# A change to a kernel

A Trainium2 kernel in raw Bass. Each change is traced through the code before it is run; then its result is given, and at the end why.

## The inputs

From the reference program:

~~~python
D_MODEL = 1024
BATCH = 1
SEQ = 256
DEPTH = 2
N_MIXERS = 2
N_HEADS = 8
HEAD_DIM = D_MODEL // N_HEADS
DIFF_HALF = HEAD_DIM // 2
MOBA_BLOCK = 256
MOBA_TOPK = 3
Q_BLOCK = 128
D_FF = -(-8 * D_MODEL // (3 * 256)) * 256
N_BUCKETS = 32
MAX_EXACT = N_BUCKETS // 2
MAX_DISTANCE = 2048
N_MOBA_LAYERS = (DEPTH + 1) // 2
N_DIFF_LAYERS = DEPTH // 2
RMS_EPS = 1e-6
NEG_INF = -1e30
DEPTH_2 = 1
N_MIXERS_2 = 3
CONF_CONV_WIDTH = 31
POOL_WINDOWS = (2, 4, 8, 16)
POOL_GROUPS = len(POOL_WINDOWS)
POOL_GROUP_DIM = D_MODEL // POOL_GROUPS
SHORT_CONV_WIDTH = 3
FFN_CONV_WIDTH = 3
D_FF_2 = 2816
LN_EPS = 1e-5
N_A = (DEPTH_2 + N_MIXERS_2 - 1) // N_MIXERS_2
N_B = (DEPTH_2 + N_MIXERS_2 - 2) // N_MIXERS_2
N_C = (DEPTH_2 + N_MIXERS_2 - 3) // N_MIXERS_2
_drawn_inputs = setup_inputs
def setup_inputs(seed=0):
    out = dict(first_inputs(seed))
    for name, value in second_inputs(seed + 1).items():
        if name != "x":
            out[name + "_2"] = value
    return out
def setup_inputs(seed=0):
    import zlib
    import numpy as np
    out = dict(_drawn_inputs(seed))
    spreads = {}
    factors = {'mod_b_2': 2.814,
     'norm_pre_mix_2': 5.671,
     'norm_post_mix_2': 6.04,
     'norm_pre_ffn_2': 4.676,
     'norm_post_ffn_2': 6.213,
     'a_pw1_b_2': 8.0,
     'a_dw_b_2': 7.641,
     'a_ln_g_2': 5.156,
     'a_ln_b_2': 8.0,
     'a_pw2_b_2': 8.0,
     'f_dw_b_2': 8.0}
    for name, (base, spread) in spreads.items():
        noise = np.random.default_rng([zlib.crc32(name.encode()), seed]).standard_normal(out[name].shape)
        drawn = base * np.exp(spread * noise) if base else spread * noise
        out[name] = __import__('jax').numpy.asarray(drawn.astype(out[name].dtype))
    for name, factor in factors.items():
        out[name] = (out[name] * factor).astype(out[name].dtype)
    return out
~~~

## The kernel

This version passes the check below. Parts that the changes do not touch are left out, as marked.

~~~python
from contextlib import ExitStack
import concourse.bass as bass
from concourse import mybir
F32 = mybir.dt.float32
F32R = mybir.dt.float32r
ALU = mybir.AluOpType
ACT = mybir.ActivationFunctionType
AX = mybir.AxisListType
P = 128
S = 256
D = 1024
H = 8
# ... lines 13 to 25 left out
LAST = 5
# ... lines 27 to 37 left out
NI_A, NI_F, NI_C = H // 2, FT // 2, KT // 2
def build(nc, x, c, rel_bias, ada_w, ada_b, norm_g, moba_w_qkv, moba_w_o, diff_w_qkv, diff_w_o,
# ... lines 40 to 43 left out
    with ExitStack() as ctx:
# ... lines 45 to 63 left out
        mix = sb("mix", [P, 2692])
# ... lines 65 to 74 left out
        work = ctx.enter_context(nc.psum_tensor("work", [P, 4, 512], F32))
# ... lines 76 to 78 left out
        qk = mix[:, 0:512]
# ... lines 80 to 136 left out
        used = [sem(f"unit_multiplied{u}") for u in range(8)]
# ... lines 138 to 161 left out
        q_ev, k_ev, s_mm, sb_done, mx_done = sem("q_ev"), sem("k_ev"), sem("s_mm"), sem("sb_done"), sem("mx_done")
# ... lines 163 to 177 left out
        def need(eng, s, v):
            if not (isinstance(v, int) and v <= 0):
                eng.wait_ge(s, v)
        def sweep(eng, peel, n, s, body):
# ... lines 182 to 187 left out
            elif end > peel:
# ... lines 189 to 202 left out
        def _(sp):
            def load(u, n, src):
                need(sp, hi[u], n)
                need(sp, lo[u], n)
# ... lines 207 to 214 left out
            def unit(s, p, i, j):
# ... lines 216 to 218 left out
                elif s == 4:
# ... lines 220 to 226 left out
            def ada_rows(layer, b2, q):
                need(sp, gemv, 48 * layer + b2 * 4 + (q - 3))
                sp.dma_start(ada_raw[:, q % 4, :],
                             ada[layer][q * P:(q + 1) * P, bass.ds(b2 * HALF, D)]).then_inc(ada_ld[q % 4], 16)
            def first_block(b):
                for q in range(KT):
                    if b and q == 0:
                        sp.wait_ge(first_mm, 1)
                    elif b:
# ... lines 236 to 249 left out
            for s in range(LAST + 1):
                more = s < LAST
                if s in (0, 2):
                    def attention_loads(i, j):
                        if isinstance(i, int) and i == NI_A:
                            if more:
                                units(s + 1, (0, 1), 0, j)
                            unit(s, 3, i - 1, j)
                            if more:
# ... lines 259 to 272 left out
                elif s == 4:
# ... lines 274 to 276 left out
                    if more:
# ... lines 278 to 281 left out
                    if more:
                        units(5, (2,), 0, 0)
                        units(5, (2,), 0, 1)
                else:
                    def ffn_loads(i, j, odd=None):
# ... lines 287 to 289 left out
                        elif isinstance(i, int) and i <= 2:
# ... lines 291 to 301 left out
                        elif more:
# ... lines 303 to 312 left out
                    if more:
# ... lines 314 to 326 left out
        def _(pool):
# ... lines 328 to 335 left out
            def gains(layer):
                need(pool, x_ready, 4 * layer)
# ... lines 338 to 368 left out
            for s in range(LAST + 1):
# ... lines 370 to 377 left out
                elif s in (1, 3):
# ... lines 379 to 416 left out
        def _(pe):
            def col_product(dst, u, n, early=None, before=None):
# ... lines 419 to 428 left out
                mm.then_inc(used[u], 1)
            def first_pair(s, units, banks, n):
                for u in units:
                    pe.wait_ge(lo[u], n + 1)
                for k in range(KT):
                    ws = slice(k * P, (k + 1) * P)
                    for c, (u, bank) in enumerate(zip(units, banks)):
                        if c == 0 and (k % 2 == 0 or k == 1):
                            pe.wait_ge(hlo, h_parts_before(s) + (1, 2, 3, 0, 4, 0, 5)[k])
                        elif k == 0:
# ... lines 439 to 442 left out
                        if k == KT - 1:
                            mm.then_inc(used[u], 1)
            def row_tile(a_h, a_l, u, n, t, first=False, end=False):
# ... lines 446 to 448 left out
                if end:
                    for f in range(2):
# ... lines 451 to 453 left out
                        mm.then_inc(*((used[u], 1) if t and f else (y_done, 1)))
                else:
# ... lines 456 to 459 left out
                    if t == TT - 1:
                        mm.then_inc(used[u], 1)
# ... lines 462 to 497 left out
            def pre_norm(s):
                if s % 2:
                    pe.wait_ge(mod_ga_used, s // 2 + 1)
                need(pe, x_ready, 2 * s)
# ... lines 502 to 515 left out
            def first_sums(b):
                for n in range(KT):
                    if n == 0 and b:
                        pe.wait_ge(first_half, 1)
                    elif n == 0 or (b and n == KT // 2):
# ... lines 521 to 526 left out
                rows = PAR_ROWS[g]
                pe.transpose(par_bank[g], prow[0:rows, g, :], ident[0:rows, 0:rows]).then_inc(par_T, 1)
            pe.wait_ge(consts, 4)
            pe.wait_ge(c_loaded, 32)
            par_columns(0)
            pe.wait_ge(csil_ready, 1)
            pe.wait_ge(bias0_loaded, 16)
            pe.matmul(mod_bank[0][:, 0:2 * KT], bias0, ident[32:32 + 2 * KT, 32:32 + 2 * KT], start=True, stop=False)
            first_columns(0)
            pe.wait_ge(rel_loaded, 48)
            pe.matmul(Y[0:H, 0, 0:REL], relt[:], onehot, start=True, stop=True).then_inc(rel_mm, 1)
            pe.wait_ge(par_loaded, 16 * 16)
            for g in range(1, len(PAR_ROWS)):
                par_columns(g)
            pe.wait_ge(rel_row, 1)
            pe.wait_ge(cols_ready, 2)
            first_sums(0)
            first_columns(1)
            pre_norm(0)
            first_sums(1)
            def attention(s):
                hb, rb, nb, nb3 = HEADS[s], ROWS[s], USE[s][0], USE[s][3]
                def head_out_T(T, n):
                    pe.wait_ge(osn, (T - hb) * 2 + 2)
                    pe.wait_ge(v_ev, n)
                    for t in range(TT):
                        mm = pe.transpose(work[:, 1, S + t * P:S + (t + 1) * P], osc[:, t, :], ident[:])
                    mm.then_inc(oT_mm, 1)
                def probs_T(T, more=True):
                    pe.wait_ge(p_done, T * 2 + 2)
                    pe.wait_ge(q_ev, (T + 2 if more else T + 1))
                    for m in range(3):
                        mm = pe.transpose(work[:, 0, m * P:(m + 1) * P], pr[:, 0, m * P:(m + 1) * P], ident[:])
                    mm.then_inc(pT_mm, 1)
                def head_values(i, j):
                    pe.wait_ge(pT_ev, i * 2 + (hb + j + 1))
                    pe.wait_ge(v_ev, i + (hb // 2 + 1))
                    if s == 2:
                        need(pe, alo, i * 2 + (rb + j))
                    v0, v1 = (vv[:, t, j * P:(j + 1) * P] for t in range(TT))
                    if s == 0:
                        pe.matmul(work[:, 3, 0:P], v0, pT[:, 0:P], start=True, stop=True)
                        pe.matmul(work[:, 3, P:S], v0, pT[:, P:S], start=True, stop=False)
                        mm = pe.matmul(work[:, 3, P:S], v1, pT[:, S:3 * P], start=False, stop=True)
                    else:
                        pe.matmul(work[:, 1, 0:P], pT[:, 0:P], v0, start=True, stop=True)
                        pe.matmul(work[:, 1, P:S], pT[:, P:S], v0, start=True, stop=False)
                        mm = pe.matmul(work[:, 1, P:S], pT[:, S:3 * P], v1, start=False, stop=True)
                    mm.then_inc(pv_mm, 1)
                def scores(T):
                    pe.wait_ge(k_ev, T + 1)
                    if s == 0:
                        need(pe, sb_done, T)
                        pe.matmul(work[:, 2, 0:P], qk[:, 0:P], qk[:, S:S + P], start=True, stop=True)
                        mm = pe.matmul(work[:, 2, P:3 * P], qk[:, P:S], qk[:, S:2 * S], start=True, stop=True)
                    else:
                        need(pe, sb_done, (T - hb) * 2 + HEADS[2])
                        for g in range(2):
                            half = slice(g * 64, (g + 1) * 64)
                            pe.matmul(work[:, 2 + g, 0:P], qk[half, 0:P], qk[half, S:S + P],
                                      start=True, stop=True)
                            mm = pe.matmul(work[:, 2 + g, P:3 * P], qk[half, P:S], qk[half, S:2 * S],
                                           start=True, stop=True)
                    mm.then_inc(s_mm, 1)
                def values(T, n):
                    pe.wait_ge(lo[4], n + 1)
                    pe.wait_ge(lo[5], n + 1)
                    if s == 2:
                        need(pe, ocp, T - hb)
                    need(pe, v_ev, n - nb + hb // 2)
                    for t in range(TT):
                        ts = slice(t * P, (t + 1) * P)
                        for k in range(KT):
                            ws = slice(k * P, (k + 1) * P)
                            for m, (h, w) in enumerate(((h_hi, whi), (h_lo, whi), (h_hi, wlo))):
                                mm = pe.matmul(work[:, 1, t * S:(t + 1) * S], h[:, k, ts], w[:, 4:6, ws],
                                               start=(k == 0 and m == 0), stop=(k == KT - 1 and m == 2))
                    mm.then_inc(used[5], 1)
                def w_o(i, j, first=False, end=False, half_way=None):
                    pe.wait_ge(alo, i * 2 + (rb + j + 1))
                    row_product(a_hi[:, j, :], a_lo[:, j, :], 6 + j, i + nb3, first, end, half_way)
                lag = 2 if s == 0 else 3
                def w_o_quarter(i, j, first):
                    pe.wait_ge(alo, i * 2 + (rb + j + 1))
                    row_quarter(a_hi[:, j, :], a_lo[:, j, :], 6 + j, i + nb3, 0, first)
                def w_o_rest(i, j, first):
                    row_quarter(a_hi[:, j, :], a_lo[:, j, :], 6 + j, i + nb3, 1, first)
                    row_tile(a_hi[:, j, :], a_lo[:, j, :], 6 + j, i + nb3, 1, first)
                def step(i, j):
                    n = i * 2 + j
                    T = n + hb
                    need(pe, pT_ev, T - 1)
                    if s and n == 0:
                        first_pair(s, (0, 2), (0, 1), nb)
                    else:
                        col_product(work[:, 0, 0:S], j, i + nb, s if n == 0 else None, used[4] if j else None)
                        if s == 0:
                            need(pe, alo, T - 1)
                        else:
                            need(pe, sb_done, n * 2 + HEADS[2])
# ... lines 627 to 644 left out
                if s == 0:
                    probs_T(T - 1, more=False)
# ... lines 647 to 651 left out
                else:
                    w_o(NI_A - 2, 1)
                    head_out_T(T - 2, T // 2)
                    probs_T(T - 1, more=False)
# ... lines 656 to 710 left out
            def conformer():
                nb, fb = USE[4][0], STEPS[4]
                def conv(i, j, half_way=None):
                    T = i * 2 + j
                    pe.wait_ge(ulo, T + 1)
                    need(pe, conv_done, T - 1)
# ... lines 717 to 730 left out
                def step(i, j):
# ... lines 732 to 744 left out
                    elif not start:
# ... lines 746 to 748 left out
                def both(i, more):
# ... lines 750 to 795 left out
            for s in range(LAST + 1):
# ... lines 797 to 803 left out
                elif s == 4:
# ... lines 805 to 808 left out
        def _(act):
            def prep(u, n):
                act.wait_ge(ld[u], n * 16 + 16)
                need(act, used[u], n)
                act.activation(whi[:, u, :], raw[:, u, :], ACT.Copy).then_inc(hi[u], 1)
# ... lines 814 to 818 left out
                        act.wait_ge(x_loaded, 32)
                    else:
                        act.wait_ge(x_ready, 2 * (s - 1) + t + 1)
                    act.activation(xs_pad[:, t, :], xt_eps[:, t, :], ACT.Square, scale=D ** -0.5,
                                   accum_out=ssx[:, t:t + 1]).then_inc(ssx_done, 1)
            def params(dst, src, s):
                act.dma_start(dst, src).then_inc(s, 16)
            def rows(src):
                return src.rearrange("a (r p) -> (a r) p", p=P)
            params(prow[0:8, 0, :], rows(c), c_loaded)
            params(prow[8:16, 0, :], rows(c_2), c_loaded)
            for t in range(TT):
                params(xt[:, t, :], x[0, t * P:(t + 1) * P, :], x_loaded)
            params(bias0, rows(ada_b[0:1, 0:2 * D]), bias0_loaded)
            params(relt[:], rel_bias, rel_loaded)
            params(onehot, bucket_onehot, rel_loaded)
            params(relrow, causal_fill, rel_loaded)
            act.wait_ge(par_T, 1)
            act.activation(csil[:], par_bank[0], ACT.Silu).then_inc(csil_ready, 1)
            pre = [norm_g[0, 0:1], norm_g[0, 2:3], norm_g[1, 0:1], norm_g[1, 2:3], norm_pre_mix_2,
                   norm_pre_ffn_2, a_pw1_b_2, a_dw_b_2, a_ln_g_2, a_ln_b_2, diff_subln_g]
            at = 0
            for src in pre:
                r = src.shape[1] // P
                params(prow[at:at + r, 1, :], rows(src), par_loaded)
                at += r
            params(prow[0:4 * FT, 2, :], rows(f_dw_w_2[0, 0:2]), par_loaded)
            params(prow[0:2 * FT, 3, :], rows(f_dw_w_2[0, 2:3]), par_loaded)
            params(prow[2 * FT:4 * FT, 3, :], rows(f_dw_b_2), par_loaded)
            params(prow[0:16 * KT, 4, :], rows(a_dw_w_2[0, 0:16]), par_loaded)
            params(prow[0:15 * KT, 5, :], rows(a_dw_w_2[0, 16:CONV]), par_loaded)
            params(lam_in, bass.AP(diff_lambda.tensor, diff_lambda.offset, [[0, P], [1, 256]]), lam_loaded)
            pre_stats(0)
            for t in range(TT):
                act.wait_ge(rsx_done, t + 1)
                act.activation(xs[:, t, :], xt[:, t, :], ACT.Copy, scale=rsx[:, t:t + 1]).then_inc(xs_ready, 1)
            at = 0
            for bank, g0, g1 in ((1, 1, 4), (2, 4, 6)):
                n = sum(PAR_ROWS[g0:g1])
                act.wait_ge(par_T, g1)
                act.activation(cols[:, at:at + n], Y[:, bank, 0:n], ACT.Copy).then_inc(cols_ready, 1)
                at += n
            def load_table(function):
                act.activation(spare, mhalf, function)
            load_table(ACT.Exp)
            for u in (0, 2):
                prep(u, 0)
# ... lines 866 to 873 stand in the diff
                    bank = x_bank(s, k)
                    act.activation(bank, bank, ACT.Identity, scale=colA[:, k:k + 1],
                                   bias=colB[:, k:k + 1]).then_inc(h32a, 1)
                def high(k0, k1, by_v, by_a):
                    need(act, h32v, h_parts_before(s) + by_v)
                    need(act, h32a, 3 * s + by_a)
                    act.activation(h_hi[:, k0:k1, :], x_parts(s, k0, k1), ACT.Copy).then_inc(hhi, 1)
                high(0, 1, 1, 0)
                scaled(2)
                high(1, 2, 2, 0)
                high(2, 4, 3, 1)
                if s == 0:
                    act.wait_ge(h32v, 4)
                scaled(5)
                high(4, 6, 4, 2)
                scaled(6)
                high(6, 8, 5, 3)
            def post_norm(s, u, n):
                for t in range(TT):
                    for f in range(2):
                        b = 2 * t + f
                        if b < 3:
                            act.wait_ge(y_done, 3 * s + b + 1)
                        else:
                            act.wait_ge(used[u], n + 1)
                        act.activation(xs[:, t, f * 512:(f + 1) * 512], Y[:, b, :], ACT.Square, scale=D ** -0.5,
                                       accum_out=ssy[:, b:b + 1]).then_inc(ssy_done, 1)
            def attention(s):
                hb, rb, nb, nb3 = HEADS[s], ROWS[s], USE[s][0], USE[s][3]
                ne = 2 if s == 0 else 4
                def probs_T(T):
                    act.wait_ge(pT_mm, T + 1)
                    need(act, pv_mm, T)
                    act.activation(pT, work[:, 0, 0:3 * P], ACT.Copy).then_inc(pT_ev, 1)
                def out_hi(i, j):
                    if s == 0:
                        act.wait_ge(pv_mm, i * 2 + (hb + j + 1))
                        src, by = work[:, 3, 0:S], 1.0
                    else:
                        act.wait_ge(oT_mm, i * 2 + (j + 1))
                        src, by = work[:, 1, S:2 * S], subg
                    need(act, used[6 + j], i + nb3)
                    act.activation(a_hi[:, j, :], src, ACT.Copy, scale=by).then_inc(ahi, 1)
                def squares(T):
                    act.wait_ge(ocp, T - hb + 1)
                    act.wait_ge(eps_column, 1)
                    for t in range(TT):
                        need(act, oT_mm, T - hb)
                        act.activation(osc_eps[:, t, :], oraw_eps[:, t, :], ACT.Square,
                                       scale=0.125, accum_out=sso[:, t:t + 1]).then_inc(oss, 1)
                def step(i, j):
                    n = i * 2 + j
                    T = n + hb
                    last = n == H - 1
# ... lines 928 to 935 stand in the diff
                        probs_T(T - 1)
                    first = s == 0 and n == 0
                    if first:
                        act.wait_ge(lam_seq, 2)
                        act.activation(lame, lamv, ACT.Exp).then_inc(lam_exp, 1)
                    elif not last:
                        prep(j, i + (nb + 1))
                        prep(2 + j, i + (nb + 1))
                    if s == 0 and n:
                        out_hi((n - 1) // 2, 1 - j)
                    if s == 2 and n:
                        squares(T - 1)
                    act.wait_ge(ng_done, T + 1)
                    for q, (a, b) in enumerate(((0, P), (P, 3 * P))):
                        for g in range(ne // 2):
                            m = q * (ne // 2) + g
                            act.activation(pr[:, g, a:b], pr[:, g, a:b], ACT.Exp, bias=mneg[:, m:m + 1],
                                           accum_out=msum[:, m:m + 1]).then_inc(ex_done, 1)
                    if s == 0 and n:
                        prep(6 + j, i + nb3)
                    elif n:
                        prep(7 - j, (n - 1) // 2 + nb3)
                    if j == 0:
                        act.wait_ge(used[5], i + (nb + 1))
                        need(act, pv_mm, T)
                        act.activation(mix[:, 512:1024], work[:, 1, :], ACT.Copy).then_inc(v_ev, 1)
                    if first:
                        prep(0, nb + 1)
                        prep(2, nb + 1)
                        prep(6, nb3)
                    if not last:
                        prep(4 + j, i + (nb + 1))
                if s == 2:
                    act.wait_ge(lam_seq, 5)
                for i in range(NI_A):
                    step(i, 0)
                    step(i, 1)
                T = hb + H
                if s == 2:
                    out_hi(NI_A - 1, 0)
                probs_T(T - 1)
                if s == 2:
                    prep(7, NI_A - 1 + nb3)
                    squares(T - 1)
                out_hi(NI_A - 1, 1)
            def gated(s):
                rb, fb, nb, nb2 = ROWS[s], STEPS[s], USE[s][0], USE[s][2]
                gate = gate_of[s]
                def step(i, j, more):
                    start = isinstance(i, int) and i == 0
                    F = i * 2 + (fb + j)
                    if not start:
                        prep(4 + j, i + nb2)
                    act.wait_ge(used[j], i + (nb + 1))
                    if not start:
                        act.wait_ge(act_done, F - 1)
                    if s == 5:
                        act.wait_ge(taps_ready, i * 2 + (3 * KT + j + 1))
                        act.activation(gate[:, j, :], work[:, 2 * j, 0:S], ACT.Identity, scale=taps[:, j, 4:5],
                                       bias=taps[:, j, 6:7]).then_inc(cv_g0, 1)
                        if more:
                            prep(j, i + (nb + 1))
                        act.wait_ge(cv_g, i * 2 + (j + 1))
                        act.activation(gate[:, j, :], gate[:, j, :], ACT.Silu).then_inc(gate_done, 1)
                    else:
                        act.activation(gate[:, j, :], work[:, 2 * j, 0:S], ACT.Silu).then_inc(gate_done, 1)
# ... lines 1002 to 1013 stand in the diff
                    step(i, 1, more)
                sweep(act, 1, NI_F, s, both)
            def conformer():
                nb, fb = USE[4][0], STEPS[4]
                gate = gate_of[4]
                for j in range(2):
                    act.wait_ge(used[6 + j], USE[4][3])
                def step(i, j, more):
                    start = isinstance(i, int) and i == 0
                    T = i * 2 + j
                    F = T + fb
                    def diags(m0, m1):
                        for m in range(m0, m1):
                            if not (start and j == 0):
                                act.wait_ge(diag_used, T * NP + (m + 1 - NP))
                            for w in range(2):
                                d = act.activation(diag[w][:, m, :], ident[:], ACT.Copy,
                                                   scale=taps[:, j, 36 + w * NP + m:37 + w * NP + m])
                            d.then_inc(diag_done, 1)
                    ahead = 2 if start and j == 0 else 3 if isinstance(T, int) and T == KT - 1 else 0
                    if more:
                        prep(j, i + (nb + 1))
                    act.wait_ge(taps_ready, i * 6 + (3 * j + 3))
                    if start:
                        diags(0, ahead)
                    act.wait_ge(used[2 + j], i + (nb + 1))
                    if not start:
                        act.wait_ge(act_done, F - 1)
                    act.activation(gate[:, j, :], work[:, 2 * j + 1, 0:S], ACT.Sigmoid,
                                   bias=taps[:, j, 32:33]).then_inc(gate_done, 1)
                    if more:
                        prep(2 + j, i + (nb + 1))
                    if not start:
                        diags(0, ahead)
                    act.wait_ge(act_done, F + 1)
                    need(act, diag_used, T * NP - NP)
                    act.activation(u_hi[:, j, :], upad[:, j, :], ACT.Copy).then_inc(uhi, 1)
                    diags(ahead, NP)
                def both(i, more):
                    step(i, 0, more)
                    step(i, 1, more)
                both(0, True)
                with act.Fori(1, NI_C - 1) as i:
                    both(i, True)
                step(NI_C - 1, 0, True)
                step(NI_C - 1, 1, False)
                act.wait_ge(diag_used, KT * NP)
# ... lines 1061 to 1067 left out
                for n, ks in enumerate(((0,), (1,), (2, 3), (4, 5), (6, 7))):
                    act.wait_ge(z_done, n + 1)
                    for k in ks:
                        a = act.activation(convT[:, k, :], convT[:, k, :], ACT.Silu, scale=cols[:, LNG + k:LNG + k + 1],
# ... lines 1072 to 1075 left out
                    act.activation(h_hi[:, hs, :], convT[:, hs, :], ACT.Copy).then_inc(p_hi, 1)
# ... lines 1077 to 1079 left out
            for s in range(LAST + 1):
# ... lines 1081 to 1091 left out
                if s == 3:
                    act.wait_ge(cols_ready, 2)
                    act.activation(tap_hi.bitcast(F32R), cols[:, ADW:ADW + CONV * KT]
                                   .rearrange("p (c t) -> p t c", t=KT), ACT.Copy).then_inc(thi, 1)
# ... lines 1096 to 1098 left out
                elif s == 4:
# ... lines 1100 to 1105 left out
        def _(dve):
            def prep(u, n):
                dve.wait_ge(hi[u], n + 1)
                dve.tensor_tensor(wlo[:, u, :], raw[:, u, :], whi[:, u, :].bitcast(F32),
                                  ALU.subtract).then_inc(lo[u], 1)
# ... lines 1111 to 1206 left out
            def attention(s):
# ... lines 1208 to 1224 left out
                        dve.tensor_scalar(osc[:, t, :], oraw[:, t, :],
                                          rso[:, t:t + 1], None, ALU.mult).then_inc(osn, 1)
                def softmax(T, h, biased, between):
                    ng = 1 if s == 0 else 2
                    n1 = (T - hb) * ng + (0 if s == 0 else HEADS[2])
                    dve.wait_ge(s_mm, T + 1)
                    need(dve, pT_mm, T)
                    for g in range(ng):
                        dve.scalar_tensor_tensor(pr[:, g, ::-1], work[:, 2 + g, 3 * P - 1::-1], scale_of[s],
                                                 head_bias[:, bass.ds(h, 1), :].rearrange("p a n -> p (a n)"),
                                                 ALU.mult, ALU.add).then_inc(sb_done, 1)
                    if biased:
                        biased()
                    dve.wait_ge(sb_done, n1 + ng)
                    for q, (a, b) in enumerate(((0, P), (P, 3 * P))):
                        dve.tensor_reduce(mmax[:, q * ng:(q + 1) * ng], pr[:, 0:ng, a:b], AX.X,
                                          ALU.max).then_inc(mx_done, 1)
                    dve.wait_ge(mx_done, T * 2 + 2)
                    dve.tensor_scalar(mneg[:, 0:2 * ng], mmax[:, 0:2 * ng], -1.0, None,
                                      ALU.mult).then_inc(ng_done, 1)
                    between()
                    n2 = (T - hb) * (2 * ng) + (0 if s == 0 else 2 * HEADS[2])
                    dve.wait_ge(ex_done, n2 + 2 * ng)
                    dve.reciprocal(mrec[:, 0:2 * ng], msum[:, 0:2 * ng]).then_inc(rc_done, 1)
                    dve.wait_ge(rc_done, T + 1)
                    if s == 0:
                        for q, (a, b) in enumerate(((0, P), (P, 3 * P))):
                            dve.tensor_scalar(pr[:, 0, a:b], pr[:, 0, a:b], mrec[:, q:q + 1], None,
                                              ALU.mult).then_inc(p_done, 1)
                        return
                    n3 = (T - hb) * 3
                    dve.tensor_scalar(lrec, mrec.rearrange("p (q g) -> p q g", g=2)[:, :, 1], lamf[:, 0:1], None,
                                      ALU.mult).then_inc(dif_seq, 1)
                    dve.wait_ge(dif_seq, n3 + 1)
                    for q, (a, b) in enumerate(((0, P), (P, 3 * P))):
                        dve.tensor_scalar(pr[:, 1, a:b], pr[:, 1, a:b], lrec[:, q:q + 1], None,
                                          ALU.mult).then_inc(dif_seq, 1)
                    for q, (a, b) in enumerate(((0, P), (P, 3 * P))):
                        dve.wait_ge(dif_seq, n3 + 2 + q)
                        dve.scalar_tensor_tensor(pr[:, 0, a:b], pr[:, 0, a:b], mrec[:, 2 * q:2 * q + 1],
                                                 pr[:, 1, a:b], ALU.mult, ALU.subtract).then_inc(p_done, 1)
                def first_attention_step(i, j):
                    n = i * 2 + j
                    last = n == H - 1
                    def sums(m0, m1):
                        for m in range(m0, m1):
                            gemv_step(0, (FIRST + m // KT) * 2, m % KT)
# ... lines 1272 to 1280 stand in the diff
                    ahead = m0 + (m1 - m0) // 2 if 1 < n and not last else m0
                    sums(m0, ahead)
                    softmax(n + hb, n, None, between)
# ... lines 1284 to 1289 stand in the diff
                        prep(4 + j, i + (nb + 1))
                def second_attention_step(i, j):
                    n = i * 2 + j
                    T = n + hb
                    last = n == H - 1
                    def between():
                        if not last:
                            if n == 2:
                                prep(6, nb3)
                            prep(j, i + (nb + 1))
                            if n != 1:
# ... lines 1301 to 1306 stand in the diff
                        copy_out(T - 1)
                    softmax(T, n, (lambda: copy_out(T - 1)) if n and n != 2 else None, between)
                    if n == 1:
                        prep(2 + j, i + (nb + 1))
                        out_lo(0, 0)
                        prep(4 + j, i + (nb + 1))
                        return
                    if n:
                        prep(7 - j, (n - 1) // 2 + nb3)
                    if last:
                        return
                    for q in {0: (4,), 4: (5,), 6: (6, 7)}.get(n, ()):
                        gemv_step(1, 2 * (NBLK - 2), q)
                    prep(4 + j, i + (nb + 1))
                for i in range(NI_A):
                    for j in range(2):
                        if s == 0:
                            first_attention_step(i, j)
                        else:
                            second_attention_step(i, j)
                T = hb + H
                if s == 0:
                    gemv_step(0, 2 * 4, 6)
                    out_lo(NI_A - 1, 1)
                    gate_a(0)
                    gemv_step(0, 2 * 4, 7)
                else:
                    out_lo(NI_A - 1, 0)
                    copy_out(T - 1)
                    prep(7, NI_A - 1 + nb3)
                    norm_out(T - 1)
                    out_lo(NI_A - 1, 1)
                    gate_a(2)
            def lam_and_gain():
                dve.wait_ge(lam_loaded, 16)
                lam = lam_in.rearrange("p (a b n) -> p a b n", a=2, b=2)
                dve.tensor_tensor(lam_pr.rearrange("p (a n) -> p a n", a=2), lam[:, :, 0, :], lam[:, :, 1, :],
                                  ALU.mult).then_inc(lam_seq, 1)
                dve.wait_ge(lam_seq, 1)
                dve.tensor_reduce(lamv, lam_pr.rearrange("p (a n) -> p a n", a=2), AX.X, ALU.add).then_inc(lam_seq, 1)
                dve.wait_ge(lam_exp, 1)
                dve.tensor_tensor(lamf[:, 1:2], lame[:, 0:1], lame[:, 1:2], ALU.subtract).then_inc(lam_seq, 1)
                dve.wait_ge(lam_seq, 3)
                dve.tensor_scalar(lamf[:, 0:1], lamf[:, 1:2], LAMBDA_INIT, None, ALU.add).then_inc(lam_seq, 1)
                dve.tensor_scalar(subg, cols[:, SUB:SUB + 1], (1.0 - LAMBDA_INIT) * 2 ** 0.5, None, ALU.mult).then_inc(lam_seq, 1)
                dve.wait_ge(lam_seq, 5)
            def gated(s):
                rb, fb, nb, nb2 = ROWS[s], STEPS[s], USE[s][0], USE[s][2]
                gate = gate_of[s]
                fdw = cols[:, FDW:FDW + 8 * FT].rearrange("p (a g t) -> p a g t", a=4, g=2)
                def step(i, j, more, odd):
# ... lines 1358 to 1360 left out
                    def sums(q):
                        if s == 5:
                            if isinstance(i, int) and 1 <= i <= 4 and q == 0:
                                gemv_step(2, 2 * NBLK - 2, 2 * (i - 1) + j)
                        elif isinstance(i, int) and i < 2:
                            gemv_step(s // 2, 2 * NBLK - 2, 4 * i + 2 * j + q)
                        else:
                            gemv_step(s // 2 + 1, i - (2 + odd), 4 * odd + 2 * j + q)
                    def low():
                        dve.wait_ge(ahi, i * 2 + (rb + j + 1))
                        dve.wait_ge(act_done, F + 1)
                        dve.tensor_tensor(a_lo[:, j, :], act32[:, j, :], a_hi[:, j, :].bitcast(F32),
                                          ALU.subtract).then_inc(alo, 1)
                    last = isinstance(i, int) and i == NI_F - 1 and j == 1
                    if s == 5:
                        dve.tensor_scalar(taps[:, j, 0:8].rearrange("p (a g t) -> p a g t", a=4, g=2),
                                          fdw[:, :, :, bass.ds(i * 2 + j, 1)], 1.0, None,
                                          ALU.mult).then_inc(taps_ready, 1)
                    late_sums = s < 5 and start and j == 0
                    if not late_sums:
                        sums(0)
                    if not start:
                        prep(4 + j, i + nb2)
                    if s == 5:
                        g, u = work[:, 2 * j, :], work[:, 2 * j + 1, :]
                        gt, ut = gate[:, j, :], act32[:, j, :]
                        dve.wait_ge(taps_ready, t1 + 3 * KT)
                        dve.wait_ge(cv_g0, t1)
                        dve.scalar_tensor_tensor(gt[:, 1:S], g[:, 0:S - 1], taps[:, j, 2:3], gt[:, 1:S],
                                                 ALU.mult, ALU.add).then_inc(cv_seq, 1)
                        lead = start and j == 0
                        if more and not lead:
                            prep(j, i + (nb + 1))
                        n = i * 6 + 3 * j
                        dve.wait_ge(cv_seq, n + 1)
                        dve.scalar_tensor_tensor(gt[:, 2:S], g[:, 0:S - 2], taps[:, j, 0:1], gt[:, 2:S],
                                                 ALU.mult, ALU.add).then_inc(cv_g, 1)
                        dve.wait_ge(used[2 + j], i + (nb + 1))
                        dve.tensor_scalar(ut, u[:, 0:S], taps[:, j, 5:6], taps[:, j, 7:8], ALU.mult,
                                          ALU.add).then_inc(cv_seq, 1)
                        dve.wait_ge(cv_seq, n + 2)
                        dve.scalar_tensor_tensor(ut[:, 1:S], u[:, 0:S - 1], taps[:, j, 3:4], ut[:, 1:S],
                                                 ALU.mult, ALU.add).then_inc(cv_seq, 1)
                        dve.wait_ge(cv_seq, n + 3)
                        dve.scalar_tensor_tensor(ut[:, 2:S], u[:, 0:S - 2], taps[:, j, 1:2], ut[:, 2:S],
                                                 ALU.mult, ALU.add).then_inc(cv_u, 1)
                        dve.wait_ge(cv_u, t1)
                        dve.wait_ge(gate_done, F + 1)
                        dve.tensor_tensor(ut, ut, gt, ALU.mult).then_inc(act_done, 1)
# ... lines 1410 to 1416 stand in the diff
                        dve.wait_ge(used[2 + j], i + (nb + 1))
# ... lines 1418 to 1430 stand in the diff
                            sums(q)
                    if s == 5 and lead:
                        prep(j, i + (nb + 1))
                        prep(2 + j, i + (nb + 1))
                def both(i, more, odd=0):
                    step(i, 0, more, odd)
                    step(i, 1, more, odd)
                gemv_start(s + 1)
                if s == 5:
                    sweep(dve, 5, NI_F, s, both)
                else:
                    both(0, True)
                    both(1, True)
                    gemv_start(s + 2)
                    with dve.Fori(2, NI_F - 2, 2) as i:
                        for odd in range(2):
                            both(i + odd, True, odd)
                    both(NI_F - 1, True)
                gate_f(s)
            def conformer():
                nb, fb = USE[4][0], STEPS[4]
                gate = gate_of[4]
                dve.memset(upad[:, :, 0:CONV - 1], 0.0).then_inc(pad_zero, 1)
                dve.wait_ge(pad_zero, 1)
                def combine(i, j):
                    T = i * 2 + j
                    dve.wait_ge(diag_used, T * NP + NP)
                    dve.wait_ge(part_done, T + 1)
                    dve.tensor_tensor(convT[:, bass.ds(T, 1), :].rearrange("p a n -> p (a n)"),
                                      Y[:, j, 0:S], part[:, j, :], ALU.add).then_inc(conv_done, 1)
                def step(i, j, more):
                    start = isinstance(i, int) and i == 0
                    last = isinstance(i, int) and i == NI_C - 1
                    T = i * 2 + j
                    F = T + fb
                    def low():
                        dve.wait_ge(uhi, T + 1)
                        dve.tensor_tensor(u_lo[:, j, :], u, u_hi[:, j, :].bitcast(F32), ALU.subtract).then_inc(ulo, 1)
                    if more:
                        prep(j, i + (nb + 1))
                    dve.wait_ge(taps_ready, i * 6 + (3 * j + 3))
                    dve.wait_ge(gate_done, F + 1)
                    u = upad[:, j, :]
                    dve.scalar_tensor_tensor(u[:, CONV - 1:PADW], work[:, 2 * j, 0:S], taps[:, j, 31:32],
                                             gate[:, j, :], ALU.add, ALU.mult).then_inc(act_done, 1)
                    if more:
                        prep(2 + j, i + (nb + 1))
                    dve.wait_ge(act_done, F + 1)
                    if last and j:
# ... lines 1480 to 1483 left out
                    for c, m in enumerate(range(NP, CONV)):
                        if last and j and c == 2:
                            low()
                        w = taps[:, j, m:m + 1]
                        sums = cacc[:, c % 2, :]
                        if c == 0:
                            v = dve.tensor_scalar(sums, u[:, m:m + S], w, taps[:, j, 33:34], ALU.mult, ALU.add)
                        elif c == 1:
                            v = dve.tensor_scalar(sums, u[:, m:m + S], w, None, ALU.mult)
                        else:
                            dve.wait_ge(tap_seq, n + (c - 1))
                            v = dve.scalar_tensor_tensor(sums, u[:, m:m + S], w, sums, ALU.mult, ALU.add)
                        v.then_inc(tap_seq, 1)
                    if j and not last:
                        combine(i, 0)
                    elif not j and not start:
# ... lines 1500 to 1502 left out
                def both(i, more):
                    step(i, 0, more)
                    step(i, 1, more)
# ... lines 1506 to 1517 left out
                for r in (2, 3):
                    dve.wait_ge(sq_done, r + 1)
                    need(dve, fold_done, r - 2)
# ... lines 1521 to 1557 left out
            for s in range(LAST + 1):
# ... lines 1559 to 1582 left out
                elif s == 4:
# ... lines 1584 to 1621 left out
~~~

## The check

Each version is built for the chip and then run in the instruction-level simulator with its race detector on. The run must end, and the outputs must be finite and agree with the reference within bounds. A version can fail by a data race, a semaphore race, a deadlock, NaN or inf, wrong values, a read of memory that it has not written, or a refusal by the build. The simulator fills memory that was never written with NaN and refuses most reads of bytes that still belong to an earlier tile.

## Change 1, to the kernel above

~~~diff
--- before.py
+++ after.py
@@ -866,8 +866,8 @@
             def pre_norm(s):
                 if s:
                     pre_stats(s)
-                if s in (2, 4):
-                    load_table(ACT.Exp if s == 2 else ACT.Sigmoid)
+                if s:
+                    load_table({2: ACT.Exp, 4: ACT.Sigmoid}.get(s, ACT.Silu))
                 act.wait_ge(mod_cols_used, s + 1)
                 def scaled(k):
                     act.wait_ge(hT, KT * s + k + 1)
@@ -928,8 +928,9 @@
                     act.wait_ge(used[j], i + (nb + 1))
                     need(act, s_mm, T)
                     act.activation(qk[:, 0:S], work[:, 0, 0:S], ACT.Copy).then_inc(q_ev, 1)
-                    act.wait_ge(used[2 + j], i + (nb + 1))
-                    act.activation(qk[:, S:2 * S], work[:, 1 if s and n == 0 else 3, 0:S], ACT.Copy).then_inc(k_ev, 1)
+                    if s == 0 or n:
+                        act.wait_ge(used[2 + j], i + (nb + 1))
+                        act.activation(qk[:, S:2 * S], work[:, 3, 0:S], ACT.Copy).then_inc(k_ev, 1)
                     if s == 2 and n > 1:
                         out_hi(i - 1, j)
                     if n:
@@ -1002,12 +1003,13 @@
                         if more:
                             prep(j, i + (nb + 1))
                     last = isinstance(i, int) and i == NI_F - 1 and j == 1
-                    if more and not last:
+                    late = last or (s < 5 and start and j == 0)
+                    if more and not late:
                         prep(2 + j, i + (nb + 1))
                     act.wait_ge(act_done, F + 1)
                     need(act, used[4 + j], i + nb2)
                     act.activation(a_hi[:, j, :], act32[:, j, :], ACT.Copy).then_inc(ahi, 1)
-                    if more and last:
+                    if more and late:
                         prep(2 + j, i + (nb + 1))
                 def both(i, more):
                     step(i, 0, more)
@@ -1272,9 +1274,7 @@
                     def between():
                         if n:
                             out_lo((n - 1) // 2, 1 - j)
-                        if last:
-                            sums(m0, m0 + 1)
-                        elif n:
+                        if n and not last:
                             prep(j, i + (nb + 1))
                             prep(2 + j, i + (nb + 1))
                     m0, m1 = HEAD_LOADS[n], HEAD_LOADS[n + 1]
@@ -1284,6 +1284,8 @@
                     if n == 0:
                         prep(0, nb + 1)
                         prep(2, nb + 1)
+                    if last:
+                        sums(m0, m0 + 1)
                     prep(6 + j, i + nb3)
                     if not last:
                         sums(ahead, m1)
@@ -1301,6 +1303,10 @@
                                 prep(2 + j, i + (nb + 1))
                         if n:
                             norm_out(T - 1)
+                    if n == 0:
+                        need(dve, s_mm, T)
+                        dve.wait_ge(used[2], nb + 1)
+                        dve.tensor_copy(qk[:, S:2 * S], work[:, 1, 0:S]).then_inc(k_ev, 1)
                     if n > 2:
                         out_lo(i - 1, j)
                     if n == 2:
@@ -1410,7 +1416,7 @@
                         if more and not lead:
                             prep(2 + j, i + (nb + 1))
                     else:
-                        if more:
+                        if more and not late_sums:
                             prep(j, i + (nb + 1))
                         if last:
                             sums(1)
@@ -1418,13 +1424,15 @@
                         dve.wait_ge(gate_done, F + 1)
                         dve.tensor_tensor(act32[:, j, :], work[:, 2 * j + 1, 0:S], gate[:, j, :],
                                           ALU.mult).then_inc(act_done, 1)
-                        if last:
+                        if late_sums:
+                            prep(j, i + (nb + 1))
+                        if last or late_sums:
                             low()
-                        elif more:
+                        if more and not last:
                             prep(2 + j, i + (nb + 1))
                         if not (late_sums or last):
                             sums(1)
-                    if s == 5 or not last:
+                    if s == 5 or not (last or late_sums):
                         low()
                     if late_sums:
                         for q in range(2):
~~~

### Trace

1. The hunks in order.
 - ACT `pre_norm`: `load_table` now runs for s = 1..5, Silu at odd s. It touches `spare` and `mhalf`.
 - ACT attention step: the K copy into `qk[:, S:2 * S]` is skipped at s = 2, n = 0. It touches `qk`, `work` bank 1, `used[2]` and `k_ev`.
 - ACT gated step: `prep(2 + j, ...)` comes after `a_hi` for s < 5, first step, j = 0. It touches `whi` unit 2, `hi[2]`, `ahi`.
 - DVE first attention: `sums(m0, m0 + 1)` of the last head leaves `between`.
 - DVE first attention: the same sum reappears after `softmax`.
 - DVE second attention: at n = 0 a `tensor_copy` takes `work[:, 1, 0:S]` to `qk[:, S:2 * S]` and increments `k_ev`.
 - DVE gated step, two hunks: for `late_sums` the order becomes multiply, `prep(0)`, `low()`, `prep(2)`.

2. Table loads. Can Silu of `mhalf` harm anything? `spare` already took the same kind of write for Exp and Sigmoid on this queue. `{2: ..., 4: ...}.get(s, ACT.Silu)` gives Silu for s = 1, 3, 5, and `if s:` skips 0. No semaphore is involved. The skill page on ScalarE says a pass places a table load before each activation that needs one, so function choice stays right. `mhalf` is already read by the Exp load before any pre-norm. Closed.

3. Gated steps, s = 1, i = 0, j = 0. ACT: Silu into `gate`, `gate_done`; then `act.wait_ge(act_done, F + 1)`, `a_hi` copy with `ahi`, then `prep(2, nb + 1)`. DVE: `wait_ge(gate_done, F + 1)`, multiply with `act_done`, `prep(0, nb + 1)` on `hi[0]`, `low()` on `ahi`, `prep(2, nb + 1)` on `hi[2]`. Is there a cycle? `hi[0]` is raised by ACT in `prep(j, i + (nb + 1))` in the unchanged part or before `act_done` is waited for; DVE no longer needs `hi[0]` before the multiply, so ACT's `act_done` wait is met earlier. `ahi` precedes `hi[2]` on ACT, and `low()` precedes `prep(2)` on DVE. The orders match, so there is no cycle on these lines.

4. Is `low()` run twice or `prep(2)` lost? For `late_sums`: `if last or late_sums: low()`, then `if more and not last: prep(2 + j)`, and the later `if s == 5 or not (last or late_sums)` is false: one `low`, one `prep`. For a middle step: `prep(2 + j)`, `sums(1)`, one `low`. For the last step: one `low` only, as previously. For s = 5, `late_sums` is false. `alo`, `lo[0]` and `lo[2]` keep their counts.

5. The operand reads of `low()`: `act32` is protected by `dve.wait_ge(act_done, F + 1)`, and `a_hi` by the `ahi` wait. The overwrite of `a_lo` follows `ahi` and, at this step, DVE's `used[2]` wait before the multiply, which PE raises after the attention's last reads of `a_lo`. Closed.

6. First attention, n = 7. `ahead = m0` there, so `sums(m0, ahead)` is empty. The single sum now follows `softmax`. Could softmax need it? Its waits are `s_mm`, `pT_mm`, `sb_done`, `mx_done`, `ex_done`, `rc_done`. ACT's exponentials wait on `ng_done`, which precedes the old place of the sum. The gemv order stays the same, as no other gemv step is printed between the two places. For n = 1..6 the two `prep` calls stay under `if n and not last`. Closed by those waits.

7. The new DVE copy at s = 2, n = 0. `T = n + hb` = 8, with `hb` = `HEADS[2]` taken as 8 after eight heads of stage 0. Operands: one PSUM input in fp32, SBUF output of 256 columns, legal for VectorE. Source written: `first_pair(s, (0, 2), (0, 1), nb)` puts K in bank 1 and increments `used[2]` on its last matmul; `dve.wait_ge(used[2], nb + 1)` covers it. PE's score reads of the old K are covered by `need(dve, s_mm, T)`, that is `s_mm >= 8`, after head 7's scores.

8. `k_ev` now has two incrementing engines. Can they meet one wait? The eighth ACT increment comes before `scores(7)`, whose `s_mm` = 8 the DVE copy waits for. The DVE increment makes 9. ACT's next increment, at n = 1, comes after `need(act, s_mm, T)` with T = 9, hence after `scores(8)`, which waited for `k_ev >= 9`. The three are strictly ordered. No semaphore race here.

9. The K copy used to carry a second order. ACT issued
 `act.activation(qk[:, 0:S], work[:, 0, 0:S], ACT.Copy).then_inc(q_ev, 1)`
 and then the K copy with `k_ev`. `scores(T)` waits `pe.wait_ge(k_ev, T + 1)` and, for s = 2, `need(pe, sb_done, (T - hb) * 2 + HEADS[2])`, then multiplies `qk[half, 0:P]` by `qk[half, S:S + P]`. While both copies sat on ACT's strict FIFO, `k_ev` = 9 came after the Q copy. Now `k_ev` = 9 comes from DVE. Which wait orders the read of `qk[:, 0:S]` after ACT's write?

10. Candidates. `sb_done >= 8` comes from stage 0 softmax. `used[0]` and `used[2]` come from PE itself. `values` waits `lo[4]`, `lo[5]` and `need(pe, v_ev, n - nb + hb // 2)` = 4, all for uses prepared before this step's ACT copy. `probs_T` does wait on `q_ev`, and called for head T-1 it waits for T+1. At n = 0 of stage 2 there is no previous head of that stage to transpose; stage 0's last call, `probs_T(T - 1, more=False)`, waits only for `q_ev` = 8. So no printed wait asks for `q_ev >= 9` before `scores(8)`.

11. Indirect route through DVE? Before its copy DVE waits `s_mm >= 8` and `used[2]`. Neither follows ACT's Q copy, which itself waits for `used[0]` and `s_mm`. DVE's next waits on ACT results, `prep(0, nb + 1)` in `between` and `ex_done`, come after `s_mm >= 9`, hence after `scores(8)`. ACT and DVE start their two copies from adjacent PE increments, so timing gives no margin: roughly 172+256 cycles at 1.2 GHz against 120+256 at 0.96 GHz.

12. PE's step between the second product and the scores is partly left out (lines 627 to 644); a `q_ev` wait there cannot be excluded. Under the old code such a wait at n = 0 would have had no purpose, and the diff has no PE hunk.

13. Bank 1 overwrite: later PE writes to `work[:, 1, ...]` follow the `k_ev` wait if they stand after `scores`; that placement is in the same omitted lines. DVE reads bank 1 and ACT reads bank 0, so those two do not collide.

14. Weighing. Gated reordering, table loads and the moved sum close. The remaining finding is at stage 2, head 0: PE reads `qk[:, 0:S]` for `scores(8)` with only DVE's `k_ev` behind it, while ACT's write of the same bytes is signalled by `q_ev` alone. On the printed lines it is unordered on every schedule, so the race detector is expected to report a data race, before any comparison of values.

Verdict before the run: it fails with a data race (chance of passing: 27 in 100).

### Result

The version failed with a data race.

~~~text
RaceCondition: Single-core race (core 0)
READ(mix) without proper synchronization with prior op WRITE(mix) which is Activation instruction #273, but this READ is only synchronized with Activation instructions through #272.
Prior Instruction I-6154 : ACT Activation wait:S[s_mm]>=8 out=[dt.float32@mix_set:[[2692, 128], [1, 256]]] in=[dt.float32@work_set:[[2048, 128], [1, 256]], 0, 1, 0] func=ActivationFunctionType.Copy  update:S[q_ev]++1
Current Instruction I-2919 :  PE Matmult wait:S[sb_done]>=8 out=[dt.float32@work_set+1024:[[2048, 128], [1, 128]]] in=[dt.float32@mix_set+256:[[2692, 64], [1, 128]], dt.float32@mix_set:[[2692, 64], [1, 128]]] start_tensor_calc=True stop_tensor_calc=True tile_size=(64, 128) tile_position=(0, 0) 
~~~

## Trying a fix

Steps 9 to 11 found this fault. Activation #273, the Q copy with `s_mm` >= 8 and `q_ev`, writes `qk[:, 0:S]`; PE's `scores(8)`, which waits `sb_done` >= 8, is ordered only through #272. The repair tried here supplies `q_ev` >= 9 before that read.

~~~diff
--- before.py
+++ after.py
@@ -581,4 +581,5 @@
                         mm = pe.matmul(work[:, 2, P:3 * P], qk[:, P:S], qk[:, S:2 * S], start=True, stop=True)
                     else:
+                        pe.wait_ge(q_ev, T + 1)
                         need(pe, sb_done, (T - hb) * 2 + HEADS[2])
                         for g in range(2):
~~~

ACT's Q copy waits only `used[0]` and `s_mm` >= 8, both raised before `scores(8)`, so `q_ev` >= 9 adds no cycle. The next `q_ev` increment waits `s_mm` >= 9, after this wait. The same wait also orders the next product into bank 0 after ACT's read of it. The remaining risk is a second hidden fault, such as a bank 1 overwrite in lines left out. Chance of passing: 87 in 100.

The patched version passed the check.

The pass confirms that the missing order was PE's wait for the query copy, and shows no second fault in the simulator; it was not run on a chip. The patch cures the fault and gives up no part of the change. At heads 1 to 7 of stage 2 the wait is redundant, since ACT's `k_ev` follows its `q_ev` there. The forecast's remark on bank 0 rests on left-out PE lines.

## Why change 1 failed

A semaphore raised by a compute instruction vouches for the compute work of its engine up to that instruction and for what that engine has itself waited for. Before the change, `k_ev` vouched for both halves of `qk`, because ACT made the key copy after the query copy in its in-order queue. Once DVE raises it at stage 2, head 0, it vouches for the key half alone.

A chip is exposed too: the Trainium skill's architecture page says that engines run in parallel and synchronize only through semaphores, and calls unsynced access to the same memory a real hazard. The matmul could read stale bytes in `qk[:, 0:S]`. Wrong values on a chip: not run.

The trace in hindsight. The forecast before the run was right. The deciding steps, 9 to 11, hold. Steps 10 and 12 rested on left-out PE lines, and step 7 took `HEADS[2]` as 8, which the value 8 in the message's `sb_done` wait supports. The result settles the doubt of step 12: no wait in the left-out lines ordered the query copy before this matmul. The patched version keeps the edits of steps 3, 6 and 8, so its pass agrees with their closures in the simulator, though no run tested those hunks alone.

To carry over. When one of two copies that feed a matmul moves to another engine, check whether the semaphore of the moved copy also stood, through the old engine's queue order, for the copy that stays. The consumer must then be ordered after each producer, by a wait of its own or through a chain of waits.
